# A change to a kernel

A Trainium2 kernel in Tile. Each change is traced through the code before it is run; then its result is given, and at the end why.

## The inputs

From the reference program:

~~~python
D_MODEL = 1024
BATCH = 1
SEQ = 1024
DEPTH = 1
CHUNK = 64
Q_BLOCK = 128
EPS = 1e-6
CONV_WIDTH = D_MODEL
CONV_KERNEL = 31
GLA_HEADS = 4
GLA_DK = D_MODEL // 2 // GLA_HEADS
GLA_DV = D_MODEL // GLA_HEADS
GLA_RANK = 16
GLA_GATE_NORM = 16.0
DIFF_HEADS = 8
DIFF_HD = D_MODEL // DIFF_HEADS // 2
DIFF_VD = 2 * DIFF_HD
FFN_HIDDEN = -(-8 * D_MODEL // (3 * 256)) * 256
IN_SPLITS = (
    CONV_WIDTH, CONV_WIDTH,
    GLA_HEADS * GLA_DK, GLA_HEADS * GLA_DK,
    GLA_HEADS * GLA_DV, GLA_HEADS * GLA_DV,
    GLA_RANK,
    DIFF_HEADS * 2 * DIFF_HD, DIFF_HEADS * 2 * DIFF_HD,
    DIFF_HEADS * DIFF_VD,
    D_MODEL, D_MODEL, D_MODEL,
)
IN_OFFSETS = tuple(sum(IN_SPLITS[:i + 1]) for i in range(len(IN_SPLITS) - 1))
IN_WIDTH = sum(IN_SPLITS)
kernel_name = 'hybrid_conv_gla_diffattn_streaming'
_first_inputs = setup_inputs
_narrow_inputs = setup_inputs
~~~

The reference program's inputs, by name, type and shape:

~~~text
x: float32 [1, 1024, 1024]
norm_mix_g: float32 [1, 1024]
w_in: float32 [1, 1024, 11280]
conv_dw: float32 [1, 31, 1024]
conv_ln_g: float32 [1, 1024]
conv_ln_b: float32 [1, 1024]
w_conv_out: float32 [1, 1024, 1024]
gla_wf_up: float32 [1, 16, 512]
gla_bf: float32 [1, 512]
gla_norm_g: float32 [1, 256]
diff_lq1: float32 [1, 64]
diff_lk1: float32 [1, 64]
diff_lq2: float32 [1, 64]
diff_lk2: float32 [1, 64]
diff_norm_g: float32 [1, 128]
w_out: float32 [1, 1024, 1024]
norm_ffn_g: float32 [1, 1024]
w_ffn_in: float32 [1, 1024, 5632]
w_ffn_out: float32 [1, 2816, 1024]
final_norm_g: float32 [1024]
~~~

## The kernel

This version passes the check below. Lines that stand in the diff are not repeated here, as marked.

~~~python
from collections import deque
import concourse.bass as bass
import concourse.tile as tile
from concourse import mybir
F32 = mybir.dt.float32
F32R = mybir.dt.float32r
U8 = mybir.dt.uint8
AF = mybir.ActivationFunctionType
ALU = mybir.AluOpType
AX = mybir.AxisListType
PSUM = bass.MemoryType.PSUM
DRAM = bass.MemoryType.DRAM
P = 128
S = 1024
D = 1024
KT = D // P
NT = S // P
HALF = 512
TAPS = 31
NH = 4
DK = 128
DV = 256
ND = 8
FT = 22
EPS = 1e-6
NEG = -3.0e38
LAMBDA_INIT = 0.2
O_VAL, O_GATE = 0, 1024
O_GQ, O_GK, O_GV, O_OG, O_F = 2048, 2560, 3072, 4096, 5120
O_DQ = 5136
O_DK, O_DV = O_DQ + 1024, O_DQ + 2048
O_MC, O_MG, O_MD = O_DQ + 3072, O_DQ + 4096, O_DQ + 5120
P_DW, P_MIX, P_LNG, P_LNB, P_FFN, P_BF, P_GN, P_DN, P_LQ = 0, 248, 256, 264, 272, 280, 284, 286, 287
P_END = P_LQ + 256
def units():
    out = []
    for h in range(NH):
        out += [("A", h), ("CV", 2 * h), ("V", h), ("OG", h), ("CV", 2 * h + 1), ("MG", h)]
    for j in range(ND // 2):
        out += [("DV", j), ("QK", 2 * j), ("MD", j), ("QK", 2 * j + 1)]
    out += [("MC", u) for u in range(4)]
    out += [("PW", u) for u in range(4)]
    out += [("WO", u) for u in range(4)]
    for j in range(FT // 2):
        out += [("FG", j), ("FU", j)]
        if j:
            out.append(("FO", j - 1))
    out.append(("FO", FT // 2 - 1))
    return out
UNITS = units()
def body(nc, tc, I, out):
    x_d, w_d, wf_d, wfup_d, par_d, cst_d, msk_d, fng_d = I
    vec, act, pe, pool, sp = nc.vector, nc.scalar, nc.tensor, nc.gpsimd, nc.sync
    cpool = tc.alloc_tile_pool(name="cpool", bufs=1)
    big = tc.alloc_tile_pool(name="big", bufs=4)
# ... lines 56 to 62 stand in the diff
    sm = cpool.tile([P, 32], F32, name="sm")
    sp.dma_start(cst, cst_d)
    sp.dma_start(par, par_d)
    ident = cst[:, 0:P]
    one = cst[:, 2 * P:2 * P + 1].broadcast_to([P, P])
    ones = cst[:, P:2 * P]
# ... lines 69 to 74 stand in the diff
        return ps.tile([P, HALF], F32, tag="pb", name="pb", bufs=4)
    def bank2():
        return ps.tile([P, 2 * HALF], F32, tag="sc", name="sc", bufs=2)
    def f(ap):
        return ap.bitcast(F32)
    def hilo(hi, lo, src):
        act.copy(hi, src)
        vec.tensor_tensor(out=lo, in0=src, in1=f(hi), op=ALU.subtract)
    def mm3(o, ah, al, bh, bl, start, stop):
        pe.matmul(o, ah, bh, start=start, stop=False)
        pe.matmul(o, ah, bl, start=False, stop=False)
        pe.matmul(o, al, bh, start=False, stop=stop)
    def rstd(dst, ss, n, width):
# ... lines 88 to 112 stand in the diff
            pt = bank()
            for t in range(4):
                pe.transpose(pt[:, t * P:(t + 1) * P], src[t][:, k * P:(k + 1) * P], ident)
            g = par[:, gcol + k:gcol + k + 1]
            act.activation(hh[half][:, k, :], pt, AF.Copy, scale=g)
            vec.scalar_tensor_tensor(out=hl[half][:, k, :], in0=pt, scalar=g, in1=f(hh[half][:, k, :]),
                                     op0=ALU.mult, op1=ALU.subtract)
    def bigset(name):
        hh = [big.tile([P, KT, HALF], F32R, tag="big", name=f"{name}h{i}") for i in range(2)]
        hl = [big.tile([P, KT, HALF], F32R, tag="big", name=f"{name}l{i}") for i in range(2)]
        return hh, hl
    def proj_t(w, c, half, hh, hl):
        wh, wl = w
        o = bank()
# ... lines 127 to 154 stand in the diff
        rstd(r, sm[:, half * 4:half * 4 + 4], D, 4)
# ... lines 156 to 168 stand in the diff
    for j in range(3):
        pool.tensor_copy(wf3[:, :, 32 * j:32 * j + 16], wf)
        sp.dma_start(wu3[32 * j:32 * j + 16, :], wfup_d)
    hilo(wf3h, wf3l, wf3)
    act.copy(wu, wu3)
    vec.tensor_tensor(out=wu[64:80], in0=wu3[64:80], in1=f(wu[64:80]), op=ALU.subtract)
    for half in range(2):
# ... lines 176 to 183 stand in the diff
    for j in range(2):
        vec.tensor_tensor(out=lt[:, j * 64:(j + 1) * 64], in0=lq[:, j * 128:j * 128 + 64],
                          in1=lq[:, j * 128 + 64:j * 128 + 128], op=ALU.mult)
    vec.tensor_reduce(out=lam[:, 0:2], in_=lt.rearrange("p (a b) -> p a b", a=2), axis=AX.X, op=ALU.add)
    act.activation(lam[:, 2:4], lam[:, 0:2], AF.Exp)
    vec.tensor_tensor(out=lam[:, 4:5], in0=lam[:, 3:4], in1=lam[:, 2:3], op=ALU.subtract)
    vec.tensor_scalar(out=lam[:, 4:5], in0=lam[:, 4:5], scalar1=-LAMBDA_INIT, scalar2=None, op0=ALU.add)
# ... lines 191 to 198 stand in the diff
                return True
# ... lines 200 to 213 stand in the diff
            if j == 0:
# ... lines 215 to 245 stand in the diff
        act.activation(t1, t1, AF.Ln, bias=1.0)
        vec.tensor_tensor(out=t2, in0=t2, in1=t1, op=ALU.subtract)
        v3 = lambda a: a.rearrange("p (n c) -> p n c", n=NT)
        for n in range(NT):
            vec.tensor_tensor_scan(out=v3(t1)[:, n, :], data0=one, data1=v3(t2)[:, n, :], initial=0.0,
                                   op0=ALU.mult, op1=ALU.add)
        dec = mix.tile([P, 16], F32, tag="dec", name="dec", bufs=2)
        act.activation(dec[:, 0:8], v3(t1)[:, :, 63], AF.Exp, scale=1.0 / 16)
        vec.tensor_tensor(out=v3(t2), in0=v3(t1), in1=v3(t1)[:, :, 63:64].broadcast_to([P, NT, P]), op=ALU.subtract)
        act.activation(dec[:, 8:16], v3(t2)[:, :, 127], AF.Exp, scale=1.0 / 16)
        act.activation(t1, t2, AF.Exp, scale=1.0 / 16)
        act.activation(t2, t2, AF.Exp, scale=-1.0 / 16)
        G[h] = {"ep": t1, "em": t2, "dec": dec}
    def gla_qk(h):
        w = unit()
        g = G[h]
# ... lines 262 to 274 stand in the diff
            pt = bank()
            for t in range(4):
                pe.transpose(pt[:, t * P:(t + 1) * P], raw[:, t * P:(t + 1) * P], ident)
            nh, nl = h2("knh"), h2("knl")
            hilo(nh, nl, pt)
            g["kn"].append((nh, nl))
            yield
    def gla_v(h):
        w = unit()
# ... lines 284 to 320 stand in the diff
        on = []
        g["on"] = on
        sh, sl = sst[:, 0:DV], sst[:, DV:2 * DV]
        ss = mix.tile([P, 8], F32, tag="ss", name="ss", bufs=2)
        rs = mix.tile([P, 8], F32, tag="rs", name="rs", bufs=2)
        for grp in range(2):
            at = bank()
            for p in range(4):
                t = slice((grp * 4 + p) * P, (grp * 4 + p + 1) * P)
                mm3(at[:, p * P:(p + 1) * P], kh[:, t], kl[:, t], qh[:, t], ql[:, t], True, True)
            a3 = lambda a: a.rearrange("p (n c) -> p n c", n=4)
            vec.copy_predicated(a3(z2), msk.unsqueeze(1).broadcast_to([P, 4, P]), a3(at))
            ah, al = h2("ah"), h2("al")
            hilo(ah, al, z2)
            yield
            oo = bank2().rearrange("p (n v) -> p n v", n=4)
            nh, nl = g["kn"][grp]
            o4 = mix.tile([P, 4, DV], F32, tag="o4", name="o4", bufs=2)
            for p in range(4):
                pp = grp * 4 + p
                t = slice(pp * P, (pp + 1) * P)
                c = slice(p * P, (p + 1) * P)
                mm3(oo[:, p, :], ah[:, c], al[:, c], vh[:, pp, :], vl[:, pp, :], True, pp == 0)
                if pp:
                    mm3(oo[:, p, :], qh[:, t], ql[:, t], sh, sl, False, True)
                if pp < NT - 1:
                    u = bank()[:, 0:DV]
                    mm3(u, nh[:, c], nl[:, c], vh[:, pp, :], vl[:, pp, :], True, True)
                    ec = dec[:, pp:pp + 1]
                    el = dec[:, 8 + pp:9 + pp]
                    ecn = dec[:, pp + 1:pp + 2]
                    if pp == 0:
                        act.activation(sf[0], u, AF.Copy, scale=el)
                    else:
                        vec.scalar_tensor_tensor(out=sf[1], in0=sf[0], scalar=ec, in1=u, op0=ALU.mult, op1=ALU.add)
                        act.activation(sf[0], sf[1], AF.Copy, scale=el)
                    act.activation(sh, sf[0], AF.Copy, scale=ecn)
                    vec.scalar_tensor_tensor(out=sl, in0=sf[0], scalar=ecn, in1=f(sh), op0=ALU.mult, op1=ALU.subtract)
                yield
            for p in range(4):
                act.activation(o4[:, p, :], oo[:, p, :], AF.Square, accum_out=ss[:, grp * 4 + p:grp * 4 + p + 1])
            rstd(rs[:, grp * 4:grp * 4 + 4], ss[:, grp * 4:grp * 4 + 4], DV, 4)
            for p in range(4):
                act.activation(o4[:, p, :], oo[:, p, :], AF.Copy, scale=rs[:, grp * 4 + p:grp * 4 + p + 1])
            on.append(o4)
            yield
    def gla_out(h):
        g = G[h]
        for grp in range(2):
            o4 = g["on"][grp]
            for v in range(2):
                pt = bank()
                for p in range(4):
                    pe.transpose(pt[:, p * P:(p + 1) * P], o4[:, p, v * P:(v + 1) * P], ident)
                y = y2("y")
                vec.scalar_tensor_tensor(out=y, in0=pt, scalar=par[:, P_GN + v:P_GN + v + 1],
                                         in1=g["gate"][v][:, hs(grp)], op0=ALU.mult, op1=ALU.mult)
                sp.dma_start(y_d[2 * h + v, :, hs(grp)], y)
                yield
        del G[h]
    A = {}
    def diff_qk(h):
        w = unit()
        a = A.setdefault(h, {})
        q0, q1, k0, k1, kl = (q4(n).bitcast(F32R) for n in ("q0", "q1", "k0", "k1", "klo"))
        a.update(q=(q0, q1), k=(k0, k1), kl=kl)
# ... lines 387 to 393 stand in the diff
            act.copy(q1[H, c], raw[H])
            vec.tensor_tensor(out=q0[H, c], in0=raw[L], in1=f(q0[L, c]), op=ALU.subtract)
            vec.tensor_tensor(out=q1[L, c], in0=raw[H], in1=f(q1[H, c]), op=ALU.subtract)
# ... lines 397 to 403 stand in the diff
            act.copy(k1[L, c], o[H])
# ... lines 405 to 429 stand in the diff
        a = A[h]
        osb = mix.tile([P, NT, P], F32, tag="o4", name="osb", bufs=2)
        ss = mix.tile([P, 8], F32, tag="ss", name="ss", bufs=2)
        rs = mix.tile([P, 8], F32, tag="rs", name="rs", bufs=2)
        r0 = mix.tile([P, 8], F32, tag="r0", name="r0", bufs=2)
        def softmax(qb):
# ... lines 436 to 463 stand in the diff
                for i in range(m):
# ... lines 465 to 491 stand in the diff
            pt = bank()
            for t in range(4):
                pe.transpose(pt[:, t * P:(t + 1) * P], osb[:, half * 4 + t, :], ident)
            yg = y2("yg")
            sp.dma_start(yg, y_d[h, :, hs(half)])
            y = y2("y")
            vec.scalar_tensor_tensor(out=y, in0=pt, scalar=dng, in1=a["gate"][:, hs(half)], op0=ALU.mult, op1=ALU.mult)
            vec.tensor_tensor(out=y, in0=y, in1=yg, op=ALU.add)
            sp.dma_start(y_d[h, :, hs(half)], y)
            yield
        del A[h]
    def conv_gate(u):
# ... lines 504 to 514 stand in the diff
        if kind not in mixing:
# ... lines 516 to 592 stand in the diff
        for t in range(4):
            tt = half * 4 + t
            xn = y4("xn")
            ssc, rc = sm[:, 16 + tt:17 + tt], sm[:, 24 + tt:25 + tt]
            act.activation(xn, x2[:, tt, :], AF.Square, accum_out=ssc)
            rstd(rc, ssc, D, 1)
            vec.tensor_scalar(out=xn, in0=x2[:, tt, :], scalar1=rc, scalar2=None, op0=ALU.mult)
            xs.append(xn)
        transposed(xs, fh, fl_, half, P_FFN)
    fng = y4("fng")
# ... lines 603 to 629 stand in the diff
                o = bank()
                for c in range(2):
                    mm3(o, m[c][0][:, tt], m[c][1][:, tt], wh[:, c, hs(half)], wl[:, c, hs(half)], c == 0, c == 1)
                xx = x2[:, t, hs(half)]
                vec.tensor_tensor(out=xx, in0=xx, in1=o, op=ALU.add)
            if j == last:
                xx = x2[:, t, :]
                xn = y4("xn")
                ssc, rc = sm[:, t:t + 1], sm[:, 8 + t:9 + t]
                act.activation(xn, xx, AF.Square, accum_out=ssc)
# ... lines 640 to 646 stand in the diff
    a = {k: np.asarray(v) for k, v in inputs.items()}
    w_in, w_pw, w_out = a["w_in"][0], a["w_conv_out"][0], a["w_out"][0]
    w_fi, w_fo = a["w_ffn_in"][0], a["w_ffn_out"][0]
    def ktiles(w, cols):
        return np.concatenate([w[:, c:c + n].reshape(KT, P, n) for c, n in cols], axis=2).transpose(1, 0, 2)
    w = np.empty((len(UNITS), 2, P, 1024), np.float32)
    for i, (kind, j) in enumerate(UNITS):
        if kind == "FO":
            w[i] = w_fo[j * 256:(j + 1) * 256].reshape(2, P, 1024)
            continue
        pair = {"A": (O_GQ, O_GK), "CV": (O_VAL, O_GATE), "QK": (O_DQ, O_DK)}
        wide = {"V": O_GV, "OG": O_OG, "MG": O_MG, "DV": O_DV, "MD": O_MD, "MC": O_MC}
        if kind in pair:
            u = ktiles(w_in, [(o + j * P, P) for o in pair[kind]])
        elif kind in wide:
            u = ktiles(w_in, [(wide[kind] + j * 256, 256)])
        elif kind in ("FG", "FU"):
            u = ktiles(w_fi, [((kind == "FU") * FT * P + j * 256, 256)])
        else:
            u = ktiles(w_pw if kind == "PW" else w_out, [(j * 256, 256)])
        w[i] = u.reshape(P, 2, 1024).transpose(1, 0, 2)
    def chan(v):
        return v.reshape(-1, P).T
    dw = a["conv_dw"][0].T.reshape(KT, P, TAPS).transpose(1, 0, 2).reshape(P, KT * TAPS)
    lq = np.concatenate([a[n][0] for n in ("diff_lq1", "diff_lk1", "diff_lq2", "diff_lk2")])
    par = np.concatenate([dw] + [chan(a[n][0]) for n in ("norm_mix_g", "conv_ln_g", "conv_ln_b", "norm_ffn_g",
                                                         "gla_bf", "gla_norm_g", "diff_norm_g")]
                         + [np.broadcast_to(lq, (P, 256))], axis=1)
    cst = np.concatenate([np.eye(P, dtype=np.float32), np.full((P, P), 1.0 / D, np.float32), np.ones((P, 8), np.float32)], axis=1)
    msk = np.triu(np.ones((P, P), np.float32))
    arrays = {
        "x_dram": a["x"].reshape(NT, P, D),
        "w_dram": w,
        "wf_dram": w_in[:, O_F:O_F + 16].reshape(KT, P, 16).transpose(1, 0, 2),
        "wfup_dram": a["gla_wf_up"][0],
        "par_dram": par,
        "cst_dram": cst,
        "msk_dram": msk,
        "fng_dram": np.broadcast_to(a["final_norm_g"], (P, D)),
    }
    return {k: np.ascontiguousarray(v) for k, v in arrays.items()}
def _program(arrays):
    import concourse.bacc as bacc
    nc = bacc.Bacc("TRN2", target_bir_lowering=False, num_devices=1, dynamic_dma_scratch_size=1024)
    ins = [nc.dram_tensor(n, v.shape, mybir.dt.from_np(v.dtype), kind="ExternalInput").ap() for n, v in arrays.items()]
    out = nc.dram_tensor("out_0_dram", (NT, P, D), F32, kind="ExternalOutput").ap()
    with tile.TileContext(nc) as tc:
        body(nc, tc, ins, out)
    return nc
def kernel(**inputs):
    from concourse.bass_utils import run_bass_kernel_spmd
    arrays = _arrays(inputs)
    nc = _program(arrays)
    r = run_bass_kernel_spmd(nc, [arrays], core_ids=[0])
    return r.results[0]["out_0_dram"].reshape(1, S, D)
~~~

## The check

Each version is built for the chip and then run in the instruction-level simulator with its race detector on. The run must end, and the outputs must be finite and agree with the reference within bounds. A version can fail by a data race, a semaphore race, a deadlock, NaN or inf, wrong values, a read of memory that it has not written, or a refusal by the build. The simulator fills memory that was never written with NaN and refuses most reads of bytes that still belong to an earlier tile. Tile gives a tile its slot at its first write; tiles of one tag take their slots in the order in which the code first writes them, while other ready work may be reordered; a deadlock over slots is found when the kernel is built.

## Change 1, to the kernel above

~~~diff
--- before.py
+++ after.py
@@ -56,7 +56,9 @@
     wp = tc.alloc_tile_pool(name="wp", bufs=2)
     dram = tc.alloc_tile_pool(name="dram", bufs=1, space=DRAM)
     ps = tc.alloc_tile_pool(name="ps", bufs=4, space=PSUM)
+    yp = tc.alloc_tile_pool(name="yp", bufs=2)
     mix = tc.alloc_tile_pool(name="mix", bufs=1)
+    y2 = lambda name: yp.tile([P, HALF], F32, tag="y2", name=name)
     cst = cpool.tile([P, 2 * P + 8], F32, name="cst")
     par = cpool.tile([P, P_END], F32, name="par")
     msk = cpool.tile([P, P], U8, name="msk")
@@ -69,6 +71,7 @@
     mhalf = cpool.tile([P, 8], F32, name="mhalf")
     vec.memset(mhalf, -0.5)
     c_d = dram.tile([KT, P, S], F32, name="c_d")
+    s_d = dram.tile([P, S], F32, name="s_d")
     y_d = dram.tile([KT, P, S], F32, name="y_d")
     g_d = dram.tile([KT, P, S], F32, name="g_d")
     def bank():
@@ -88,25 +91,37 @@
         vec.tensor_scalar(out=dst, in0=ss, scalar1=1.0 / n, scalar2=EPS, op0=ALU.mult, op1=ALU.add)
         pool.tensor_tensor(out=dst, in0=dst, in1=mhalf[:, 0:width], op=ALU.pow)
     ready = deque()
-    state = {"n": 0}
-    def prefetch():
-        i = state["n"]
-        if i >= len(UNITS):
-            return
-        state["n"] += 1
+    state = {"n": 0, "gen": None}
+    def pieces(i):
         wh = wp.tile([P, 2048], F32R, tag="wh", name="wh")
         wl = wp.tile([P, 2048], F32R, tag="wl", name="wl")
+        ready.append((wh, wl))
         for hf in range(2):
             raw = wp.tile([P, 1024], F32, tag="wr", name="wr")
             sp.dma_start(raw, w_d[i, hf])
-            sl = slice(hf * 1024, (hf + 1) * 1024)
-            hilo(wh[:, sl], wl[:, sl], raw)
-        ready.append((wh, wl))
+            for q in range(2):
+                sl = slice(hf * 1024 + q * 512, hf * 1024 + (q + 1) * 512)
+                hilo(wh[:, sl], wl[:, sl], raw[:, q * 512:(q + 1) * 512])
+                yield
+    def wfinish():
+        if state["gen"] is not None:
+            for _ in state["gen"]:
+                pass
+            state["gen"] = None
+    def wstart():
+        if state["n"] < len(UNITS):
+            state["gen"] = pieces(state["n"])
+            state["n"] += 1
+    def wpiece():
+        if state["gen"] is not None and next(state["gen"], 0) == 0:
+            state["gen"] = None
     def unit():
+        wfinish()
         if not ready:
-            prefetch()
+            wstart()
+            wfinish()
         wh, wl = ready.popleft()
-        prefetch()
+        wstart()
         return wh.rearrange("p (k c) -> p k c", k=KT), wl.rearrange("p (k c) -> p k c", k=KT)
     def transposed(src, hh, hl, half, gcol):
         for k in range(KT):
@@ -127,28 +142,35 @@
         for k in range(KT):
             mm3(o, wh[:, k, c * P:(c + 1) * P], wl[:, k, c * P:(c + 1) * P],
                 hh[half][:, k, :], hl[half][:, k, :], k == 0, k == KT - 1)
+            if k in (2, 5):
+                yield
         return o
     def proj_n(w, t, hh, hl):
         wh, wl = w
-        o = bank()[:, 0:256]
-        half, tt = t // 4, slice((t % 4) * P, (t % 4 + 1) * P)
-        for k in range(KT):
-            mm3(o, hh[half][:, k, tt], hl[half][:, k, tt], wh[:, k, :], wl[:, k, :], k == 0, k == KT - 1)
-        return o
+        o = bank()
+        for i in range(2):
+            half, tt = t // 4, slice((t + i) % 4 * P, ((t + i) % 4 + 1) * P)
+            for k in range(KT):
+                mm3(o[:, i * 256:(i + 1) * 256], hh[half][:, k, tt], hl[half][:, k, tt],
+                    wh[:, k, :], wl[:, k, :], k == 0, k == KT - 1)
+                if i * KT + k in (5, 10):
+                    yield
+        return o.rearrange("p (a b) -> p a b", a=2)
     def hs(half):
         return slice(half * HALF, (half + 1) * HALF)
     mskf = mix.tile([P, P], F32, tag="o4", name="mskf", bufs=2)
     sp.dma_start(mskf, msk_d)
     vec.tensor_copy(msk, mskf)
-    q4 = lambda name="q4": mix.tile([P, S + 32], F32, tag="q4", name=name, bufs=8)
+    q4 = lambda name="q4": mix.tile([P, S + 32], F32, tag="q4", name=name, bufs=10)
     hh, hl = bigset("h")
-    prefetch()
+    wstart()
+    wfinish()
     for half in range(2):
         xs = []
         for t in range(4):
             xt = q4("xt")[:, 0:D]
             sp.dma_start(xt, x_d[half * 4 + t])
-            junk = mix.tile([P, S], F32, tag="e4", name="junk", bufs=3)
+            junk = mix.tile([P, S], F32, tag="e4", name="junk", bufs=2)
             act.activation(junk, xt, AF.Square, accum_out=sm[:, half * 4 + t:half * 4 + t + 1])
             xs.append(xt)
         r = sm[:, 8 + half * 4:12 + half * 4]
@@ -156,13 +178,15 @@
         for t in range(4):
             vec.tensor_scalar(out=xs[t], in0=xs[t], scalar1=r[:, t:t + 1], scalar2=None, op0=ALU.mult)
         transposed(xs, hh, hl, half, P_MIX)
-    wf = mix.tile([P, KT, 16], F32, tag="h2", name="wf", bufs=8)
-    wf3 = mix.tile([P, KT, 80], F32, tag="e4", name="wf3", bufs=3)
+    wf = mix.tile([P, KT, 16], F32, tag="h2", name="wf", bufs=10)
+    wf3 = mix.tile([P, KT, 80], F32, tag="e4", name="wf3", bufs=2)
     wf3h = q4("wf3h")[:, 0:KT * 80].bitcast(F32R).rearrange("p (k c) -> p k c", k=KT)
     wf3l = q4("wf3l")[:, 0:KT * 80].bitcast(F32R).rearrange("p (k c) -> p k c", k=KT)
-    wu3 = mix.tile([80, 512], F32, tag="h2", name="wu3", bufs=8)
-    wu = cpool.tile([80, 512], F32R, name="wu")
-    fl = cpool.tile([80, S], F32R, name="fl")
+    wu3 = mix.tile([80, 512], F32, tag="h2", name="wu3", bufs=10)
+    ws = q4("ws").bitcast(F32R)
+    wu, sst = ws[0:80, 0:HALF], ws[:, HALF:2 * HALF]
+    fl4 = q4("fl").bitcast(F32R)
+    fl = [fl4[0:80, hs(i)] for i in range(2)]
     sp.dma_start(wf, wf_d)
     vec.memset(wf3, 0.0)
     vec.memset(wu3, 0.0)
@@ -176,8 +200,8 @@
         o = bank()[0:80, :]
         for k in range(KT):
             mm3(o, wf3h[:, k, :], wf3l[:, k, :], hh[half][:, k, :], hl[half][:, k, :], k == 0, k == KT - 1)
-        act.copy(fl[:, hs(half)], o)
-        vec.tensor_tensor(out=fl[32:48, hs(half)], in0=o[32:48], in1=f(fl[32:48, hs(half)]), op=ALU.subtract)
+        act.copy(fl[half], o)
+        vec.tensor_tensor(out=fl[half][32:48], in0=o[32:48], in1=f(fl[half][32:48]), op=ALU.subtract)
     lq = par[:, P_LQ:P_LQ + 256]
     lam = cpool.tile([P, 8], F32, name="lam")
     lt = cpool.tile([P, 128], F32, name="lt")
@@ -191,8 +215,12 @@
     nlam = lam[:, 4:5]
     vec.tensor_scalar(out=lam[:, 5:6], in0=par[:, P_DN:P_DN + 1], scalar1=1.0 - LAMBDA_INIT, scalar2=None, op0=ALU.mult)
     dng = lam[:, 5:6]
-    convq, compq = deque(), deque()
-    def step(q):
+    queues = {"conv": deque(), "comp": deque()}
+    owed = {q: 0.0 for q in queues}
+    rate = {"conv": 0.9, "comp": 0.5}
+    ticks = [0]
+    def step(name):
+        q = queues[name]
         while q:
             try:
                 next(q[0])
@@ -200,14 +228,23 @@
             except StopIteration:
                 q.popleft()
         return False
-    def pump(n=1):
-        step(convq)
-        for _ in range(n):
-            step(compq)
-    def drain(q):
-        while step(q):
+    def tick():
+        if ticks[0] % 3 == 0:
+            wpiece()
+        ticks[0] += 1
+        for q in queues:
+            owed[q] += rate[q]
+            while owed[q] >= 1.0:
+                owed[q] -= 1.0
+                if not step(q):
+                    owed[q] = 0.0
+    def run(gen):
+        for _ in gen:
+            tick()
+    def drain(q, left=0):
+        while len(queues[q]) > left and step(q):
             pass
-    y2 = lambda name: mix.tile([P, HALF], F32, tag="y2", name=name, bufs=2)
+    csum = q4("csum")[:, 0:S]
     def conv_taps(ct, up, acc):
         for j in range(TAPS):
             w = par[:, P_DW + ct * TAPS + j:P_DW + ct * TAPS + j + 1]
@@ -215,31 +252,36 @@
                 vec.tensor_scalar(out=acc, in0=up[:, j:j + S], scalar1=w, scalar2=None, op0=ALU.mult)
             else:
                 vec.scalar_tensor_tensor(out=acc, in0=up[:, j:j + S], scalar=w, in1=acc, op0=ALU.mult, op1=ALU.add)
-            if j % 4 == 3:
-                yield
+            yield
         sp.dma_start(c_d[ct], acc)
+        if ct == 0:
+            vec.tensor_copy(csum, acc)
+        else:
+            vec.tensor_tensor(out=csum, in0=csum, in1=acc, op=ALU.add)
+        if ct == KT - 1:
+            sp.dma_start(s_d, csum)
     def conv_unit(ct):
         w = unit()
         up, acc = q4("up"), q4("acc")
         vec.memset(up[:, 0:TAPS - 1], 0.0)
         for half in range(2):
-            o = proj_t(w, 1, half, hh, hl)
+            o = yield from proj_t(w, 1, half, hh, hl)
             sg = y2("sg")
             act.activation(sg, o, AF.Sigmoid)
             yield
-            o = proj_t(w, 0, half, hh, hl)
+            o = yield from proj_t(w, 0, half, hh, hl)
             vec.tensor_tensor(out=up[:, TAPS - 1 + half * HALF:TAPS - 1 + (half + 1) * HALF], in0=o, in1=sg, op=ALU.mult)
             yield
-        convq.append(conv_taps(ct, up, acc[:, 0:S]))
-    e4 = lambda name: mix.tile([P, S], F32, tag="e4", name=name, bufs=3)
-    h2 = lambda name, dt=F32R: mix.tile([P, HALF], dt, tag="h2", name=name, bufs=8)
+        queues["conv"].append(conv_taps(ct, up, acc[:, 0:S]))
+    e4 = lambda name: mix.tile([P, S], F32, tag="e4", name=name, bufs=2)
+    h2 = lambda name, dt=F32R: mix.tile([P, HALF], dt, tag="h2", name=name, bufs=10)
     G = {}
     def decay(h):
         t1, t2 = e4("t1"), e4("t2")
         b = par[:, P_BF + h:P_BF + h + 1]
         for half in range(2):
             o = bank()
-            pe.matmul(o, wu[:, h * DK:(h + 1) * DK], fl[:, hs(half)], start=True, stop=True)
+            pe.matmul(o, wu[:, h * DK:(h + 1) * DK], fl[half], start=True, stop=True)
             act.activation(t1[:, hs(half)], o, AF.Abs, bias=b)
             vec.tensor_scalar(out=t2[:, hs(half)], in0=o, scalar1=b, scalar2=0.0, op0=ALU.add, op1=ALU.min)
         act.activation(t1, t1, AF.Exp, scale=-1.0)
@@ -262,13 +304,13 @@
         qh, ql, kh, kl = (q4(n).bitcast(F32R) for n in ("qh", "ql", "kh", "kl"))
         g["q"], g["k"], g["kn"] = (qh, ql), (kh, kl), []
         for half in range(2):
-            o = proj_t(w, 0, half, hh, hl)
+            o = yield from proj_t(w, 0, half, hh, hl)
             raw = h2("qraw", F32)
             vec.scalar_tensor_tensor(out=raw, in0=o, scalar=DK ** -0.5, in1=g["ep"][:, hs(half)], op0=ALU.mult, op1=ALU.mult)
             hilo(qh[:, hs(half)], ql[:, hs(half)], raw)
             yield
         for half in range(2):
-            o = proj_t(w, 1, half, hh, hl)
+            o = yield from proj_t(w, 1, half, hh, hl)
             raw = h2("kraw", F32)
             vec.tensor_tensor(out=raw, in0=o, in1=g["em"][:, hs(half)], op=ALU.mult)
             hilo(kh[:, hs(half)], kl[:, hs(half)], raw)
@@ -284,37 +326,35 @@
         vh = mix.tile([P, NT, DV], F32R, tag="v8", name="vh", bufs=3)
         vl = mix.tile([P, NT, DV], F32R, tag="v8", name="vl", bufs=3)
         G[h]["v"] = (vh, vl)
-        for t in range(NT):
-            o = proj_n(w, t, hh, hl)
-            hilo(vh[:, t, :], vl[:, t, :], o)
-            if t % 2:
-                yield
-        compq.append(gla_core(h))
+        for t in range(0, NT, 2):
+            o = yield from proj_n(w, t, hh, hl)
+            hilo(vh[:, t:t + 2, :], vl[:, t:t + 2, :], o)
+            yield
+        queues["comp"].append(gla_core(h))
     g4 = lambda name: mix.tile([P, S], F32, tag="g4", name=name, bufs=2)
     def gla_og(h):
         w = unit()
         G[h]["gate"] = [g4("gate"), g4("gate")]
         for c in range(2):
             for half in range(2):
-                o = proj_t(w, c, half, hh, hl)
+                o = yield from proj_t(w, c, half, hh, hl)
                 act.activation(G[h]["gate"][c][:, hs(half)], o, AF.Silu)
                 yield
     def gla_mg(h):
         w = unit()
         for c in range(2):
             for half in range(2):
-                o = proj_t(w, c, half, hh, hl)
+                o = yield from proj_t(w, c, half, hh, hl)
                 sg = h2("sgm", F32)
                 act.activation(sg, o, AF.Sigmoid)
                 gt = G[h]["gate"][c][:, hs(half)]
                 vec.tensor_tensor(out=gt, in0=gt, in1=sg, op=ALU.mult)
                 G[h].setdefault("out", {})
                 yield
-        compq.append(gla_out(h))
+        queues["comp"].append(gla_out(h))
     zs = q4("zs")
     z2, sf = zs[:, 0:HALF], [zs[:, HALF + i * DV:HALF + (i + 1) * DV] for i in range(2)]
     vec.memset(z2, 0.0)
-    sst = mix.tile([P, 2 * DV], F32R, tag="sst", name="sst", bufs=1)
     def gla_core(h):
         g = G[h]
         (qh, ql), (kh, kl), (vh, vl), dec = g["q"], g["k"], g["v"], g["dec"]
@@ -387,7 +427,7 @@
         L, H = slice(0, 64), slice(64, 128)
         for half in range(2):
             c = hs(half)
-            o = proj_t(w, 0, half, hh, hl)
+            o = yield from proj_t(w, 0, half, hh, hl)
             raw = h2("qraw", F32)
             act.activation(raw, o, AF.Copy, scale=0.125)
             act.copy(q0[L, c], raw[L])
@@ -397,7 +437,7 @@
             yield
         for half in range(2):
             c = hs(half)
-            o = proj_t(w, 1, half, hh, hl)
+            o = yield from proj_t(w, 1, half, hh, hl)
             act.copy(k0[L, c], o[L])
             act.copy(k1[H, c], o[H])
             act.copy(k0[H, c], o[L])
@@ -405,25 +445,24 @@
             vec.tensor_tensor(out=kl[L, c], in0=o[L], in1=f(k0[L, c]), op=ALU.subtract)
             vec.tensor_tensor(out=kl[H, c], in0=o[H], in1=f(k1[H, c]), op=ALU.subtract)
             yield
-        compq.append(diff_core(h))
+        queues["comp"].append(diff_core(h))
     def diff_v(j):
         w = unit()
         vs = [mix.tile([P, NT, 2, P], F32R, tag="v8", name="dv", bufs=3) for _ in range(2)]
         for i in range(2):
             A.setdefault(2 * j + i, {})["v"] = vs[i]
-        for t in range(NT):
-            o = proj_n(w, t, hh, hl)
+        for t in range(0, NT, 2):
+            o = yield from proj_n(w, t, hh, hl)
             for i in range(2):
-                hilo(vs[i][:, t, 0, :], vs[i][:, t, 1, :], o[:, i * P:(i + 1) * P])
-            if t % 2:
-                yield
+                hilo(vs[i][:, t:t + 2, 0, :], vs[i][:, t:t + 2, 1, :], o[:, :, i * P:(i + 1) * P])
+            yield
     def diff_m(j):
         w = unit()
         for c in range(2):
             gt = g4("dgate")
             A.setdefault(2 * j + c, {})["gate"] = gt
             for half in range(2):
-                o = proj_t(w, c, half, hh, hl)
+                o = yield from proj_t(w, c, half, hh, hl)
                 act.activation(gt[:, hs(half)], o, AF.Sigmoid)
                 yield
     def diff_core(h):
@@ -436,28 +475,36 @@
             n = (qb + 1) * P
             t = slice(qb * P, (qb + 1) * P)
             st_ = mix.tile([P, 8], F32, tag="st", name="st", bufs=4)
-            pr = []
+            p0 = e4("p")
+            if n <= HALF:
+                s2 = bank2().rearrange("p (a b) -> p a b", a=2)
+                sc = [s2[:, i, 0:n] for i in range(2)]
+            else:
+                sc = [bank2()[:, 0:n], bank2()[:, 0:n]]
             for i in range(2):
                 L = slice(64 * i, 64 * i + 64)
-                sc = bank2()
                 for b in range((n + HALF - 1) // HALF):
                     c = slice(b * HALF, min(n, (b + 1) * HALF))
-                    pe.matmul(sc[:, c], a["q"][i][:, t], a["k"][i][:, c], start=True, stop=False)
-                    pe.matmul(sc[:, c], a["q"][i][L, t], a["kl"][L, c], start=False, stop=True)
-                vec.memset(sc[0:64, n - 64:n], NEG)
-                vec.tensor_reduce(out=st_[:, i:i + 1], in_=sc[:, 0:n], axis=AX.X, op=ALU.max, negate=True)
-                p = e4("p")
-                act.activation(p[:, 0:n], sc[:, 0:n], AF.Exp, bias=st_[:, i:i + 1], accum_out=st_[:, 2 + i:3 + i])
-                pr.append(p)
+                    pe.matmul(sc[i][:, c], a["q"][i][:, t], a["k"][i][:, c], start=True, stop=False)
+                    pe.matmul(sc[i][:, c], a["q"][i][L, t], a["kl"][L, c], start=False, stop=True)
+                if n > HALF:
+                    vec.memset(sc[i][0:64, n - 64:n], NEG)
+                    vec.tensor_reduce(out=st_[:, i:i + 1], in_=sc[i], axis=AX.X, op=ALU.max, negate=True)
+            if n <= HALF:
+                vec.memset(s2[0:64, :, n - 64:n], NEG)
+                vec.tensor_reduce(out=st_[:, 0:2], in_=s2[:, :, 0:n], axis=AX.X, op=ALU.max, negate=True)
+            for i in range(2):
+                act.activation((p0[:, 0:n], sc[1])[i], sc[i], AF.Exp, bias=st_[:, i:i + 1],
+                               accum_out=st_[:, 2 + i:3 + i])
             vec.reciprocal(st_[:, 4:6], st_[:, 2:4])
             vec.tensor_scalar(out=st_[:, 6:7], in0=st_[:, 2:3], scalar1=st_[:, 5:6], scalar2=nlam,
                               op0=ALU.mult, op1=ALU.mult)
-            vec.scalar_tensor_tensor(out=pr[0][:, 0:n], in0=pr[1][:, 0:n], scalar=st_[:, 6:7], in1=pr[0][:, 0:n],
+            vec.scalar_tensor_tensor(out=p0[:, 0:n], in0=sc[1], scalar=st_[:, 6:7], in1=p0[:, 0:n],
                                      op0=ALU.mult, op1=ALU.add)
-            return pr[0], st_
-        def values(qb, pd, st_):
-            ov = bank()
+            return p0, st_
+        def turn(qb, pd):
             nk = qb + 1
+            parts = []
             for g0 in range(0, nk, 4):
                 m = min(4, nk - g0)
                 pt = bank()
@@ -465,27 +512,33 @@
                     pe.transpose(pt[:, i * P:(i + 1) * P], pd[:, (g0 + i) * P:(g0 + i + 1) * P], ident)
                 th, tl = h2("th"), h2("tl")
                 hilo(th[:, 0:m * P], tl[:, 0:m * P], pt[:, 0:m * P])
-                for i in range(m):
-                    k = g0 + i
-                    c = slice(i * P, (i + 1) * P)
-                    pe.matmul(ov[:, 0:2 * P], th[:, c], a["v"][:, k].rearrange("p a b -> p (a b)"), start=k == 0, stop=False)
-                    pe.matmul(ov[:, 0:P], tl[:, c], a["v"][:, k, 0, :], start=False, stop=k == nk - 1)
+                parts.append((th, tl))
+            return parts
+        def values(qb, parts, st_):
+            ov = bank()
+            nk = qb + 1
+            for k in range(nk):
+                th, tl = parts[k // 4]
+                c = slice(k % 4 * P, (k % 4 + 1) * P)
+                pe.matmul(ov[:, 0:2 * P], th[:, c], a["v"][:, k].rearrange("p a b -> p (a b)"), start=k == 0, stop=False)
+                pe.matmul(ov[:, 0:P], tl[:, c], a["v"][:, k, 0, :], start=False, stop=k == nk - 1)
             r = st_[:, 4:5]
             act.activation(osb[:, qb, :], ov[:, 0:P], AF.Copy, scale=r)
             vec.scalar_tensor_tensor(out=osb[:, qb, :], in0=ov[:, P:2 * P], scalar=r, in1=osb[:, qb, :],
                                      op0=ALU.mult, op1=ALU.add)
             jk = mix.tile([P, P], F32, tag="jk", name="jk", bufs=1)
             act.activation(jk, osb[:, qb, :], AF.Square, accum_out=ss[:, qb:qb + 1])
-        prev = None
-        for qb in range(NT):
-            cur = softmax(qb)
-            yield
-            if prev is not None:
-                values(qb - 1, *prev)
-                yield
-            prev = cur
-        values(NT - 1, *prev)
-        yield
+        pend, parts = {}, {}
+        for i in range(NT + 2):
+            if i < NT:
+                pend[i] = softmax(i)
+                yield
+            if 0 <= i - 1 < NT:
+                parts[i - 1] = turn(i - 1, pend[i - 1][0])
+                yield
+            if 0 <= i - 2 < NT:
+                values(i - 2, parts.pop(i - 2), pend.pop(i - 2)[1])
+                yield
         rstd(rs, ss, P, 8)
         vec.tensor_tensor(out=osb, in0=osb, in1=rs.unsqueeze(2).broadcast_to([P, NT, P]), op=ALU.mult)
         for half in range(2):
@@ -504,11 +557,47 @@
         w = unit()
         for c in range(2):
             for half in range(2):
-                o = proj_t(w, c, half, hh, hl)
+                o = yield from proj_t(w, c, half, hh, hl)
                 sg = y2("sgc")
                 act.activation(sg, o, AF.Sigmoid)
                 sp.dma_start(g_d[2 * u + c, :, hs(half)], sg)
                 yield
+    def conv_norm(cs):
+        csum = y4("csum")
+        sp.dma_start(csum, s_d)
+        for ct in range(KT):
+            c = y4("c")
+            sp.dma_start(c, c_d[ct])
+            cs.append(c)
+        mean = bank2()
+        for half in range(2):
+            pe.matmul(mean[:, hs(half)], ones, csum[:, hs(half)], start=True, stop=True)
+        yield
+        var = y4("var")
+        for ct in range(KT):
+            vec.tensor_tensor(out=cs[ct], in0=cs[ct], in1=mean, op=ALU.subtract)
+            if ct == 0:
+                act.activation(var, cs[ct], AF.Square)
+            else:
+                sq = y4("sq")
+                act.activation(sq, cs[ct], AF.Square)
+                vec.tensor_tensor(out=var, in0=var, in1=sq, op=ALU.add)
+            yield
+        vs = bank()
+        for t in range(NT):
+            pe.matmul(vs[:, t:t + 1], var[:, t * P:(t + 1) * P], ones[:, 0:1], start=True, stop=True)
+        rs = tail.tile([P, 8], F32, tag="rs", name="rs")
+        rstd(rs, vs[:, 0:8], 1, 8)
+        yield
+        rb = bank2()
+        for t in range(NT):
+            pe.matmul(rb[:, t * P:(t + 1) * P], rs[:, t:t + 1].broadcast_to([P, P]), ident, start=True, stop=True)
+        yield
+        for ct in range(KT):
+            vec.tensor_tensor(out=cs[ct], in0=cs[ct], in1=rb, op=ALU.mult)
+            act.activation(cs[ct], cs[ct], AF.Silu, bias=par[:, P_LNB + ct:P_LNB + ct + 1],
+                           scale=par[:, P_LNG + ct:P_LNG + ct + 1])
+            yield
     mixing = {"A": gla_qk, "V": gla_v, "OG": gla_og, "MG": gla_mg, "CV": conv_unit,
               "QK": diff_qk, "DV": diff_v, "MD": diff_m, "MC": conv_gate}
     for kind, i in UNITS:
@@ -516,77 +605,63 @@
             break
         if kind == "A":
             decay(i)
-        for _ in mixing[kind](i):
-            pump(3 if kind in ("QK", "DV", "MD", "MC") else 2)
-        if kind == "MC" and i == 0:
-            drain(convq)
-            drain(compq)
-    mix.release()
-    tail = tc.alloc_tile_pool(name="tail", bufs=1)
-    y4 = lambda name, dt=F32: tail.tile([P, S], dt, tag="y4", name=name, bufs=16)
-    t2 = lambda name: tail.tile([P, HALF], F32, tag="t2", name=name, bufs=4)
-    x2 = tail.tile([P, NT, D], F32, tag="x2", name="x2")
-    cs = []
-    acc = y4("acc")
-    for ct in range(KT):
-        c = y4("c")
-        sp.dma_start(c, c_d[ct])
-        if ct == 1:
-            vec.tensor_tensor(out=acc, in0=cs[0], in1=c, op=ALU.add)
-        elif ct > 1:
-            vec.tensor_tensor(out=acc, in0=acc, in1=c, op=ALU.add)
-        cs.append(c)
-    sq = y4("sq")
-    mean = bank2()
+        if kind == "DV" and i == 0:
+            drain("conv")
+            rate["comp"] = 1.2
+        if kind in ("DV", "MD", "QK"):
+            drain("comp", 1)
+        if kind == "MC" and i == 2:
+            drain("comp")
+            mix.release()
+            tail = tc.alloc_tile_pool(name="tail", bufs=1)
+            y4 = lambda name, dt=F32: tail.tile([P, S], dt, tag="y4", name=name, bufs=16)
+            t2 = lambda name: tail.tile([P, HALF], F32, tag="t2", name=name, bufs=4)
+            x2 = tail.tile([P, NT, D], F32, tag="x2", name="x2")
+            us = []
+            queues["comp"].append(conv_norm(us))
+            rate["comp"] = 1.5
+        run(mixing[kind](i))
+    drain("comp")
+    uh, ul = bigset("u")
     for half in range(2):
-        pe.matmul(mean[:, hs(half)], ones, acc[:, hs(half)], start=True, stop=True)
-    var = y4("var")
-    for ct in range(KT):
-        vec.tensor_tensor(out=cs[ct], in0=cs[ct], in1=mean, op=ALU.subtract)
-        if ct == 0:
-            act.activation(var, cs[ct], AF.Square)
-        else:
-            act.activation(sq, cs[ct], AF.Square)
-            vec.tensor_tensor(out=var, in0=var, in1=sq, op=ALU.add)
-    vps = bank2()
-    for half in range(2):
-        pe.matmul(vps[:, hs(half)], ones, var[:, hs(half)], start=True, stop=True)
-    vec.tensor_scalar(out=acc, in0=vps, scalar1=EPS, scalar2=None, op0=ALU.add)
-    act.activation(acc, acc, AF.Sqrt)
-    vec.reciprocal(acc, acc)
-    uh, ul = bigset("u")
-    for ct in range(KT):
-        vec.tensor_tensor(out=cs[ct], in0=cs[ct], in1=acc, op=ALU.mult)
-        act.activation(cs[ct], cs[ct], AF.Silu, bias=par[:, P_LNB + ct:P_LNB + ct + 1],
-                       scale=par[:, P_LNG + ct:P_LNG + ct + 1])
-        for half in range(2):
-            hilo(uh[half][:, ct, :], ul[half][:, ct, :], cs[ct][:, hs(half)])
+        for ct in range(KT):
+            hilo(uh[half][:, ct, :], ul[half][:, ct, :], us[ct][:, hs(half)])
     yt = []
-    for u in range(4):
-        w = unit()
-        for c in range(2):
-            k = 2 * u + c
-            yh, yl = y4("yh", F32R), y4("yl", F32R)
-            yt.append((yh, yl))
-            for half in range(2):
+    def pointwise(u):
+        w = unit()
+        yt.extend([(y4("yh", F32R), y4("yl", F32R)) for _ in range(2)])
+        for half in range(2):
+            for c in range(2):
+                k = 2 * u + c
+                yh, yl = yt[k]
                 sg, yb = t2("sg"), t2("yb")
                 sp.dma_start(sg, g_d[k, :, hs(half)])
                 sp.dma_start(yb, y_d[k, :, hs(half)])
-                o = proj_t(w, c, half, uh, ul)
+                o = yield from proj_t(w, c, half, uh, ul)
                 vec.tensor_tensor(out=sg, in0=o, in1=sg, op=ALU.mult)
                 vec.tensor_tensor(out=yb, in0=yb, in1=sg, op=ALU.add)
                 hilo(yh[:, hs(half)], yl[:, hs(half)], yb)
+                yield
+    for u in range(4):
+        run(pointwise(u))
     for t in range(NT):
         sp.dma_start(x2[:, t, :], x_d[t])
+    def out_proj(u):
+        wh, wl = unit()
+        for t in range(0, NT, 2):
+            o = bank()
+            for i in range(2):
+                tt = slice((t + i) * P, (t + i + 1) * P)
+                for k in range(KT):
+                    mm3(o[:, i * 256:(i + 1) * 256], yt[k][0][:, tt], yt[k][1][:, tt], wh[:, k, :], wl[:, k, :],
+                        k == 0, k == KT - 1)
+                    if i * KT + k in (5, 10):
+                        yield
+            xx = x2[:, t:t + 2, u * 256:(u + 1) * 256]
+            vec.tensor_tensor(out=xx, in0=xx, in1=o.rearrange("p (a b) -> p a b", a=2), op=ALU.add)
+            yield
     for u in range(4):
-        wh, wl = unit()
-        for t in range(NT):
-            o = bank()[:, 0:256]
-            tt = slice(t * P, (t + 1) * P)
-            for k in range(KT):
-                mm3(o, yt[k][0][:, tt], yt[k][1][:, tt], wh[:, k, :], wl[:, k, :], k == 0, k == KT - 1)
-            xx = x2[:, t, u * 256:(u + 1) * 256]
-            vec.tensor_tensor(out=xx, in0=xx, in1=o, op=ALU.add)
+        run(out_proj(u))
     fh, fl_ = bigset("f")
     for half in range(2):
         xs = []
@@ -603,27 +678,26 @@
     sp.dma_start(fng, fng_d)
     last = FT // 2 - 1
     mids = {}
-    for kind, j in [u for u in UNITS if u[0] in ("FG", "FO")]:
-        if kind == "FG":
-            wg = unit()
-            wu_ = unit()
-            m = []
+    def ffn_in(j, m):
+        wg = unit()
+        wfinish()
+        wu_ = unit()
+        m.extend([(y4("mh", F32R), y4("ml", F32R)) for _ in range(2)])
+        for half in range(2):
             for c in range(2):
-                mh, ml = y4("mh", F32R), y4("ml", F32R)
-                m.append((mh, ml))
-                for half in range(2):
-                    o = proj_t(wg, c, half, fh, fl_)
-                    sg = t2("sg")
-                    act.activation(sg, o, AF.Silu)
-                    o = proj_t(wu_, c, half, fh, fl_)
-                    vec.tensor_tensor(out=sg, in0=o, in1=sg, op=ALU.mult)
-                    hilo(mh[:, hs(half)], ml[:, hs(half)], sg)
-            mids[j] = m
-            continue
+                mh, ml = m[c]
+                o = yield from proj_t(wg, c, half, fh, fl_)
+                sg = t2("sg")
+                act.activation(sg, o, AF.Silu)
+                yield
+                o = yield from proj_t(wu_, c, half, fh, fl_)
+                vec.tensor_tensor(out=sg, in0=o, in1=sg, op=ALU.mult)
+                hilo(mh[:, hs(half)], ml[:, hs(half)], sg)
+                yield
+    def ffn_out(j, m):
         wh, wl = unit()
         wh = wh.rearrange("p k c -> p (k c)").rearrange("p (f n) -> p f n", f=2)
         wl = wl.rearrange("p k c -> p (k c)").rearrange("p (f n) -> p f n", f=2)
-        m = mids.pop(j)
         for t in range(NT):
             tt = slice(t * P, (t + 1) * P)
             for half in range(2):
@@ -640,7 +714,14 @@
                 rstd(rc, ssc, D, 1)
                 vec.scalar_tensor_tensor(out=xn, in0=xx, scalar=rc, in1=fng, op0=ALU.mult, op1=ALU.mult)
                 sp.dma_start(out[t], xn)
-    for p in (tail, ps, dram, wp, big, cpool):
+            yield
+    for kind, j in [u for u in UNITS if u[0] in ("FG", "FO")]:
+        if kind == "FG":
+            mids[j] = []
+            run(ffn_in(j, mids[j]))
+        else:
+            run(ffn_out(j, mids.pop(j)))
+    for p in (tail, yp, ps, dram, wp, big, cpool):
         p.release()
 def _arrays(inputs):
     import numpy as np
~~~

### Trace

1. The diff in order.
   - New pool `yp` takes over tag `y2`, and new DRAM tile `s_d` is added.
   - `prefetch` becomes generator `pieces`, driven by `wstart/wpiece/wfinish` (tags `wh`, `wl`, `wr`, 2 slots each).
   - `proj_t` and `proj_n` become generators, and `proj_n` packs two groups into one bank.
   - `q4` goes 8 to 10, `e4` 3 to 2, `h2` 8 to 10. `wu`, `sst` and `fl` move into `q4` tiles.
   - `pump` becomes `tick/run/drain`, with rates 0.9 and 0.5, later 1.2 and 1.5. A running `csum` is added.
   - `softmax` exponentiates in PSUM. `turn` is split from `values` in a three-stage pipeline.
   - `conv_norm` runs during MC 2 and 3, after an early `mix.release()`. The tail loops become generators.

2. Space. Per partition `mix` changes by +8448 (`q4`), -4096 (`e4`), +4096 (`h2`), -2048 (`sst`) and -4096 (`y2`, now in `yp`). `yp` adds 4096 and `cpool` loses 6144 (`wu`, `fl`), so the net is +256 B.
   - Whole: `big` 65536, `wp` 40960, `cpool` about 4064, `yp` 4096.
   - `mix`: 42240 + 8192 + 20480 + 24576 + 8192 + 8192 + about 960 = 112832.
   - Sum about 227488. The Trainium skill gives 224 KiB active (229376); `dynamic_dma_scratch_size=1024` leaves 228352. It fits by under 1 KiB.
   - `tail` is 32768 + 65536 + 8192 + 32, smaller than `mix`. PSUM stays 4 + 2×2 banks. Release order `tail, yp, ps` follows allocation.

3. Weight stream. Can `unit()` pop a tile that is not written? `pieces` does `ready.append` before its first write, but `unit` opens with `wfinish()`, so all four `hilo` calls are traced before `popleft`. `next(gen, 0) == 0` is true only at exhaustion, because a yield gives None. In `ffn_in`, `wg` and `wu_` hold both `wh` slots while `wpiece` traces a third first write. That write waits for readers of `wg` traced later. Those readers need only `pb`, `t2` and `y4`, so they proceed. The old code traced this third write even earlier. UNITS order FG, FU, FO(j-1) matches the calls.

4. `q4` in the GLA phase. Long-lived: `ws`, `fl4`, `zs`, `csum`. A0 adds four (7 held, since `csum` is unwritten), and CV0 adds `up0`, `acc0` (9).
   - After 24 ticks (21 tap steps) CV1's `up1` takes slot 10. `csum` is first written after tap 30 of conv 0, when `up0` has its last reader, so a slot comes free for it. `acc0` frees after its copy and DMA, then `acc1` enters.
   - At CV2: four long-lived, `up1`, `acc1` and four of A1 make 10, so the memset of `up2` waits. Is that a cycle? The remaining taps of conv 1 read `up1`, write `acc1` and `csum`, and need no new slot, bank or `y2`. They are ready and release `up1`. The next `q4` first write is `acc2`, traced after conv 1 ends. No cycle.

5. Does `gla_core(h)` finish before A(h+1) takes its `q4`? OG, CV and MG give 12 ticks each; 36 at 0.5 is 18 steps against 12 yields in the printed core. Yes. `gla_out(h)` sits before `gla_core(h+1)` in the queue, so both `o4` tiles and both `g4` gates come free. `v8` needs 2 of 3.

6. Diff phase slots. Each QK takes five `q4`, so two heads take exactly 10; the GLA tiles have had their last access by then. `drain("comp", 1)` before QK(h+2) leaves only core h+1. Before DV(j+1) the one surviving core holds one `v8`, and two are free. Core 2j reads its gate after 24 steps; MD(j) registers it at once and writes it within 6 ticks. A drain that pops one core may take one step of the next, which is only a softmax.

7. Pipeline tiles. At step i, `p_i` and `p_(i-1)` are live: 2 `e4`. `st_` has three live of 4. `turn(i-1)` adds up to four `h2` beside four of block i-2: 8, plus one `qraw`, of 10. For i=0 only softmax runs; for i=9 only `values(7)`.

8. Softmax operands. For n ≤ 512, `s2[:, 0]` and `s2[:, 1]` are separate banks of one `sc` tile, so neither start flag disturbs the other. For n = 1024 both `sc` slots are used. The exponent written onto `sc[1]` is F32, legal for ScalarE in PSUM. `scalar_tensor_tensor` then has one PSUM input and one SBUF input, inside the skill page's limit of one from PSUM on VectorE. The 3-D memset masks both maps and precedes the reduce.

9. `proj_n` and `out_proj`: columns 0:256 close at k = 7 before columns 256:512 start in the same bank. The Trainium skill's PSUM page says the first matmul clears bits of the whole bank, not data, so the closed half keeps its sums. The groups never interleave; work in the yields uses other tiles. `(t + i) % 4` stays inside one half because t is even.

10. Aliased tiles. `wu` is written on partitions 0:80 of columns 0:512, `sst` on columns 512:1024; neither read passes its writes. The matmuls read `sh` only from `pp` = 1, after `pp` = 0 wrote it. `fl[half]` is filled for both halves before `decay`.

11. `conv_norm`. `drain("conv")` at DV 0 ends all eight convolutions, so `s_d` and `c_d` are written before the loads. Eight one-column matmuls give var/D with positions on partitions, and `rstd` adds EPS and takes the power -0.5. `rs` broadcast against `ident` gives `rs[n, t]` on every row, the needed layout. GpSimd touches only SBUF `dst` and `mhalf`. `y4` holds `csum`, eight `c`, `var` and `sq`, under 16. All 19 yields fit in 24 ticks at 1.5, and a drain follows.

12. Early release. Everything in `mix` is drained before `mix.release()`. MC 2 and 3 use `yp`, `wp`, `ps`, `big` and the new tail, and no tile of `mix`. `sg` from `y2` crosses yields in `conv_unit`, next to at most one `y` of `gla_out`: two slots.

13. Weighing. No step leaves an open fault. The riskiest new access is the first write of `up` when all ten `q4` slots are held; it closes because the pending taps allocate nothing. Next is the space margin of under 1 KiB with growth of 256 B. The forecast is that the version builds, ends and agrees.

Verdict before the run: it passes the check (chance of passing: 82 in 100).

### Result

The version passed the check.

## Why change 1 passed

A near version deadlocked:

~~~text
DeadlockException: Deadlock detected!
Tile dv_7285 (needed by I-7372, InstTensorCopy from kernel.py::84) is waiting for a slot of tag 'v8' of pool 'mix' (bufs=3); all of that tag's slots are held by dv_5938, dv_5939, dv_7284.
Tile sc_7961 (needed by I-7962, InstMatmult from kernel.py::481) is waiting for a slot of tag 'sc' (without tag= or offset=, a tile's tag is its name) of pool 'ps' (bufs=2); all of that tag's slots are held by sc_7885, sc_7914.
Tile p_7884 (needed by I-7893, InstActivation from kernel.py::491) is waiting for a slot of tag 'e4' of pool 'mix' (bufs=3); all of that tag's slots are held by p_7446, p_7582, p_7883.
[cut]
~~~

From that version to this one (the hunks that bear on the fault; 9 others are left out):

~~~diff
--- before.py
+++ after.py
@@ -241,7 +242,8 @@
         for _ in gen:
             tick()
-    def drain(q):
-        while step(q):
+    def drain(q, left=0):
+        while len(queues[q]) > left and step(q):
             pass
+    csum = q4("csum")[:, 0:S]
     def conv_taps(ct, up, acc):
         for j in range(TAPS):
@@ -266,6 +274,6 @@
             yield
         queues["conv"].append(conv_taps(ct, up, acc[:, 0:S]))
-    e4 = lambda name: mix.tile([P, S], F32, tag="e4", name=name, bufs=3)
-    h2 = lambda name, dt=F32R: mix.tile([P, HALF], dt, tag="h2", name=name, bufs=8)
+    e4 = lambda name: mix.tile([P, S], F32, tag="e4", name=name, bufs=2)
+    h2 = lambda name, dt=F32R: mix.tile([P, HALF], dt, tag="h2", name=name, bufs=10)
     G = {}
     def decay(h):
@@ -469,5 +476,5 @@
             t = slice(qb * P, (qb + 1) * P)
             st_ = mix.tile([P, 8], F32, tag="st", name="st", bufs=4)
-            pr = [e4("p"), e4("p")]
+            p0 = e4("p")
             if n <= HALF:
                 s2 = bank2().rearrange("p (a b) -> p a b", a=2)
@@ -484,16 +491,16 @@
                     vec.memset(sc[i][0:64, n - 64:n], NEG)
                     vec.tensor_reduce(out=st_[:, i:i + 1], in_=sc[i], axis=AX.X, op=ALU.max, negate=True)
-                    yield
             if n <= HALF:
                 vec.memset(s2[0:64, :, n - 64:n], NEG)
                 vec.tensor_reduce(out=st_[:, 0:2], in_=s2[:, :, 0:n], axis=AX.X, op=ALU.max, negate=True)
             for i in range(2):
-                act.activation(pr[i][:, 0:n], sc[i], AF.Exp, bias=st_[:, i:i + 1], accum_out=st_[:, 2 + i:3 + i])
+                act.activation((p0[:, 0:n], sc[1])[i], sc[i], AF.Exp, bias=st_[:, i:i + 1],
+                               accum_out=st_[:, 2 + i:3 + i])
             vec.reciprocal(st_[:, 4:6], st_[:, 2:4])
             vec.tensor_scalar(out=st_[:, 6:7], in0=st_[:, 2:3], scalar1=st_[:, 5:6], scalar2=nlam,
                               op0=ALU.mult, op1=ALU.mult)
-            vec.scalar_tensor_tensor(out=pr[0][:, 0:n], in0=pr[1][:, 0:n], scalar=st_[:, 6:7], in1=pr[0][:, 0:n],
+            vec.scalar_tensor_tensor(out=p0[:, 0:n], in0=sc[1], scalar=st_[:, 6:7], in1=p0[:, 0:n],
                                      op0=ALU.mult, op1=ALU.add)
-            return pr[0], st_
+            return p0, st_
         def turn(qb, pd):
             nk = qb + 1
@@ -525,5 +532,5 @@
         for i in range(NT + 2):
             if i < NT:
-                pend[i] = yield from softmax(i)
+                pend[i] = softmax(i)
                 yield
             if 0 <= i - 1 < NT:
@@ -606,8 +608,8 @@
         if kind == "DV" and i == 0:
             drain("conv")
-            rate["comp"] = 1.15
-            queues["ln"].extend([conv_norm(0), conv_norm(1)])
+            rate["comp"] = 1.2
+        if kind in ("DV", "MD", "QK"):
+            drain("comp", 1)
         if kind == "MC" and i == 2:
-            drain("ln")
             drain("comp")
             mix.release()
~~~

The place most easily broken is tag `v8` at each `DV` after the first. `diff_v` takes two of three slots, so at most one earlier head may still hold its values. The passing code ensures this with `if kind in ("DV", "MD", "QK"):` and `drain("comp", 1)`: every core but the newest is traced to its end first.

The near version lacked it. In its deadlock `dv_7285` waits while `dv_5938`, `dv_5939` and `dv_7284` hold the slots: an earlier pair, both unreleased, and the first of the next.

The counts agree. A core there has 26 yields plus 8 inside `softmax` (two for each of the four blocks with `n > HALF`), 34 in all. From the end of a pair's first `QK` to the next `DV` lie the 12 ticks of `MD` and the 12 of the second `QK`, counted in the units of this version: 24 ticks, which at 1.15 give 27 steps. The last readers of `dv_5938` were thus traced after the write needing its slot. Here the core has 26 yields and 24 ticks at 1.2 give 28 steps; the drain makes it sure.

The message also shows `p_7884` waiting on `e4`, with `p_7446`, `p_7582` and `p_7883` held. `softmax` then took two `p` tiles; now one, with `sc[1]` exponentiated in PSUM. How the waits close into a ring is not shown, since part of the message is cut. The rule on slots comes from the stated check and the message. The drain alone: not run.

On a chip. No chip run of this version is shown, and a pass in the simulator leaves that open.

The trace in hindsight. The forecast was right. Step 6 decided it: `drain("comp", 1)` leaves one core, "holds one `v8`, and two are free", which is the tag the near version ran out of. Step 7 closed `e4` with two live `p` tiles in two slots, and step 8 the operands in `sc`. Step 2's limit of 228352 rests on a guess that the printed `dynamic_dma_scratch_size=1024` is the whole reserve; the pass settles that the build accepts the sum. It also settles, for the build, step 4's doubt over `up2` waiting on ten `q4` slots. Step 13 ranked that wait first and did not name `v8`, whose margin the near run shows to be the one that had failed.

To carry over. When work is interleaved by rates, count the consumer's yields against the ticks available before the producer's next tiles are written. Check that a drain, or a rate counted to suffice, puts the last readers of the old slots first, or that those readers do not wait on the new tiles' writes.
